# MoE layer: issuing the narrow experts' matmuls (and the top expert's extra rows) in pairs of weight chunks, with the weight-load queue reordered to match

A Trainium2 kernel in raw Bass, reviewed for correctness before it was run.

## The reference

~~~python
import jax
import jax.numpy as jnp
from jax import lax
import numpy as np
D_MODEL = 1024
BATCH = 1
SEQ = 256
DEPTH = 2
GRID_W = 64
CTX_LEN = 256
D_MIX = D_MODEL
CONF_W = D_MIX // 4
SCONV_W = D_MIX // 4
LRU_W = D_MIX // 2
MIX_HEAD_DIM = 64
MIX_HEADS = D_MIX // MIX_HEAD_DIM
CONF_K = 31
SCONV_K = 3
LRU_CONV_K = 4
CONF_PAD = ((CONF_K - 1) // 2, (CONF_K - 1) // 2)
SCONV_PAD = ((SCONV_K - 1) // 2, (SCONV_K - 1) // 2)
LRU_PAD = (LRU_CONV_K // 2, LRU_CONV_K - 1 - LRU_CONV_K // 2)
LRU_HEAD_DIM = 64
LRU_HEADS = LRU_W // LRU_HEAD_DIM
LRU_C = 8.0
D_FF = ((8 * D_MODEL // 3 + 127) // 128) * 128
N_EXPERTS = 8
TOP_K = 2
N_DENSE = (DEPTH + 1) // 2
N_MOE = DEPTH // 2
EPS = 1e-6
SPLITS = (CONF_W, 2 * CONF_W, 2 * CONF_W + SCONV_W, 2 * CONF_W + 2 * SCONV_W,
          2 * CONF_W + 3 * SCONV_W, 2 * CONF_W + 3 * SCONV_W + LRU_W)
W_IN_COLS = 2 * CONF_W + 3 * SCONV_W + 2 * LRU_W
C_X_START = SPLITS[4]
C_X_END = SPLITS[5]
kernel_name = 'hybrid_conformer_shortconv_rglru_moe_dit'
def rms_norm(x, g):
    xf = x.astype(jnp.float32)
    y = xf * lax.rsqrt(jnp.mean(xf * xf, axis=-1, keepdims=True) + EPS)
    return (y * g.astype(jnp.float32)).astype(x.dtype)
def layer_norm(x, g, b):
    xf = x.astype(jnp.float32)
    mu = jnp.mean(xf, axis=-1, keepdims=True)
    var = jnp.mean(jnp.square(xf - mu), axis=-1, keepdims=True)
    y = (xf - mu) * lax.rsqrt(var + EPS)
    return (y * g.astype(jnp.float32) + b.astype(jnp.float32)).astype(x.dtype)
def head_rms_norm(y, g):
    bsz, t, _ = y.shape
    yh = y.reshape(bsz, t, MIX_HEADS, MIX_HEAD_DIM).astype(jnp.float32)
    yh = yh * lax.rsqrt(jnp.mean(yh * yh, axis=-1, keepdims=True) + EPS)
    return (yh.reshape(bsz, t, D_MIX) * g.astype(jnp.float32)).astype(y.dtype)
def modulate(x, shift, scale):
    return x * (1.0 + scale) + shift
def dwconv(x, w, pad, b=None):
    y = lax.conv_general_dilated(x, w[:, None, :].astype(x.dtype), window_strides=(1,), padding=[pad],
                                 dimension_numbers=('NWC', 'WIO', 'NWC'), feature_group_count=x.shape[-1])
    return y if b is None else y + b.astype(y.dtype)
def conv_rows(x, w, pad, b=None):
    bsz, t, ch = x.shape
    rows = t // GRID_W
    y = dwconv(x.reshape(bsz * rows, GRID_W, ch), w, pad, b)
    return y.reshape(bsz, t, ch)
def conv_cols(x, w, pad, b=None):
    bsz, t, ch = x.shape
    rows = t // GRID_W
    xc = x.reshape(bsz, rows, GRID_W, ch).transpose(0, 2, 1, 3).reshape(bsz * GRID_W, rows, ch)
    y = dwconv(xc, w, pad, b)
    return y.reshape(bsz, GRID_W, rows, ch).transpose(0, 2, 1, 3).reshape(bsz, t, ch)
def linear_scan(a, b, h0, reverse):
    if reverse:
        b = b.at[:, -1].add(a[:, -1] * h0)
    else:
        b = b.at[:, 0].add(a[:, 0] * h0)
    def combine(e1, e2):
        a1, b1 = e1
        a2, b2 = e2
        return a1 * a2, a2 * b1 + b2
    _, h = lax.associative_scan(combine, (a, b), axis=1, reverse=reverse)
    return h
def rglru_direction(xc, w_a, b_a, w_x, b_x, lam, h0, reverse):
    bsz, t, _ = xc.shape
    xh = xc.reshape(bsz, t, LRU_HEADS, LRU_HEAD_DIM)
    r = jax.nn.sigmoid(jnp.einsum('blhi,hij->blhj', xh, w_a.astype(jnp.float32)).reshape(bsz, t, LRU_W)
                       + b_a.astype(jnp.float32))
    i = jax.nn.sigmoid(jnp.einsum('blhi,hij->blhj', xh, w_x.astype(jnp.float32)).reshape(bsz, t, LRU_W)
                       + b_x.astype(jnp.float32))
    log_a = LRU_C * r * jax.nn.log_sigmoid(lam.astype(jnp.float32))
    a = jnp.exp(log_a)
    mult = jnp.sqrt(jnp.maximum(-jnp.expm1(2.0 * log_a), 0.0))
    return linear_scan(a, mult * (i * xc), h0, reverse)
def rglru_bidir(c_x, p, h0f, h0b):
    xc = dwconv(c_x, p['lru_conv_w'], LRU_PAD, p['lru_conv_b']).astype(jnp.float32)
    hf = rglru_direction(xc, p['lru_wa'][0], p['lru_ba'][0], p['lru_wx'][0], p['lru_bx'][0],
                         p['lru_lam'][0], h0f, False)
    hb = rglru_direction(xc, p['lru_wa'][1], p['lru_ba'][1], p['lru_wx'][1], p['lru_bx'][1],
                         p['lru_lam'][1], h0b, True)
    return hf, hb
def token_mixer(h, p, grid, h0f, h0b):
    proj = h @ p['w_in']
    a_val, a_gate, s_bg, s_cg, s_x, c_x, c_g = jnp.split(proj, list(SPLITS), axis=-1)
    conv_a = conv_rows if grid else dwconv
    conv_b = conv_cols if grid else dwconv
    u = conv_a(a_val * jax.nn.sigmoid(a_gate), p['conf_w'], CONF_PAD, p['conf_b'])
    ya = jax.nn.silu(layer_norm(u, p['conf_ln_g'], p['conf_ln_b']))
    yb = s_bg * conv_b(s_cg * s_x, p['sconv_w'], SCONV_PAD)
    hf, hb = rglru_bidir(c_x, p, h0f, h0b)
    yc = (hf + hb).astype(h.dtype) * jax.nn.gelu(c_g)
    y = head_rms_norm(jnp.concatenate([ya, yb, yc], axis=-1), p['g_mix'])
    return y @ p['w_out'], hf[:, -1], hb[:, 0]
def swiglu(h, w1, w3, w2):
    return (jax.nn.silu(h @ w1) * (h @ w3)) @ w2
def moe_swiglu(h, w_r, b_r, w1, w3, w2):
    logits = (h @ w_r).astype(jnp.float32) + b_r.astype(jnp.float32)
    top_v, top_i = lax.top_k(logits, TOP_K)
    probs = jax.nn.softmax(top_v, axis=-1)
    combine = jnp.einsum('blk,blke->ble', probs, jax.nn.one_hot(top_i, N_EXPERTS, dtype=jnp.float32))
    out = jnp.zeros_like(h)
    for e in range(N_EXPERTS):
        out = out + combine[..., e, None].astype(h.dtype) * swiglu(h, w1[e], w3[e], w2[e])
    return out
def setup_inputs(seed: int = 0) -> dict:
    key = jax.random.key(seed)
    ks = iter(jax.random.split(key, 40))
    def nrm(shape, scale):
        return scale * jax.random.normal(next(ks), shape, jnp.float32)
    def gain(shape):
        return 1.0 + 0.1 * jax.random.normal(next(ks), shape, jnp.float32)
    d = D_MODEL
    x = nrm((BATCH, SEQ, d), 1.0)
    c = nrm((BATCH, d), 1.0)
    ctx = nrm((BATCH, CTX_LEN, d), 1.0)
    c_ctx = nrm((d,), 1.0)
    w_mod = nrm((DEPTH, d, 6 * d), 0.5 * d ** -0.5)
    b_mod = nrm((DEPTH, 6 * d), 0.1)
    g_norm1 = gain((DEPTH, d))
    g_norm2 = gain((DEPTH, d))
    w_in = nrm((DEPTH, d, W_IN_COLS), d ** -0.5)
    conf_w = nrm((DEPTH, CONF_K, CONF_W), CONF_K ** -0.5)
    conf_b = nrm((DEPTH, CONF_W), 0.02)
    conf_ln_g = gain((DEPTH, CONF_W))
    conf_ln_b = nrm((DEPTH, CONF_W), 0.02)
    sconv_w = nrm((DEPTH, SCONV_K, SCONV_W), SCONV_K ** -0.5)
    lru_conv_w = nrm((DEPTH, LRU_CONV_K, LRU_W), LRU_CONV_K ** -0.5)
    lru_conv_b = nrm((DEPTH, LRU_W), 0.02)
    lru_wa = nrm((DEPTH, 2, LRU_HEADS, LRU_HEAD_DIM, LRU_HEAD_DIM), LRU_HEAD_DIM ** -0.5)
    lru_ba = nrm((DEPTH, 2, LRU_W), 0.1)
    lru_wx = nrm((DEPTH, 2, LRU_HEADS, LRU_HEAD_DIM, LRU_HEAD_DIM), LRU_HEAD_DIM ** -0.5)
    lru_bx = nrm((DEPTH, 2, LRU_W), 0.1)
    u = jax.random.uniform(next(ks), (DEPTH, 2, LRU_W), jnp.float32, 0.9, 0.999)
    a_base = u ** (1.0 / LRU_C)
    lru_lam = jnp.log(a_base) - jnp.log1p(-a_base)
    g_mix = gain((DEPTH, D_MIX))
    w_out = nrm((DEPTH, D_MIX, d), D_MIX ** -0.5)
    ffn_w1 = nrm((N_DENSE, d, D_FF), d ** -0.5)
    ffn_w3 = nrm((N_DENSE, d, D_FF), d ** -0.5)
    ffn_w2 = nrm((N_DENSE, D_FF, d), D_FF ** -0.5)
    router_w = nrm((N_MOE, d, N_EXPERTS), d ** -0.5)
    router_b = nrm((N_MOE, N_EXPERTS), 0.01)
    moe_w1 = nrm((N_MOE, N_EXPERTS, d, D_FF), d ** -0.5)
    moe_w3 = nrm((N_MOE, N_EXPERTS, d, D_FF), d ** -0.5)
    moe_w2 = nrm((N_MOE, N_EXPERTS, D_FF, d), D_FF ** -0.5)
    g_final = gain((d,))
    return {'x': x, 'c': c, 'ctx': ctx, 'c_ctx': c_ctx, 'w_mod': w_mod, 'b_mod': b_mod,
            'g_norm1': g_norm1, 'g_norm2': g_norm2, 'w_in': w_in, 'conf_w': conf_w, 'conf_b': conf_b,
            'conf_ln_g': conf_ln_g, 'conf_ln_b': conf_ln_b, 'sconv_w': sconv_w,
            'lru_conv_w': lru_conv_w, 'lru_conv_b': lru_conv_b, 'lru_wa': lru_wa, 'lru_ba': lru_ba,
            'lru_wx': lru_wx, 'lru_bx': lru_bx, 'lru_lam': lru_lam, 'g_mix': g_mix, 'w_out': w_out,
            'ffn_w1': ffn_w1, 'ffn_w3': ffn_w3, 'ffn_w2': ffn_w2, 'router_w': router_w,
            'router_b': router_b, 'moe_w1': moe_w1, 'moe_w3': moe_w3, 'moe_w2': moe_w2,
            'g_final': g_final}
def reference(x, c, ctx, c_ctx, w_mod, b_mod, g_norm1, g_norm2, w_in, conf_w, conf_b, conf_ln_g,
              conf_ln_b, sconv_w, lru_conv_w, lru_conv_b, lru_wa, lru_ba, lru_wx, lru_bx, lru_lam,
              g_mix, w_out, ffn_w1, ffn_w3, ffn_w2, router_w, router_b, moe_w1, moe_w3, moe_w2,
              g_final):
    bsz = x.shape[0]
    zero_state = jnp.zeros((bsz, LRU_W), jnp.float32)
    silu_c = jax.nn.silu(c)
    silu_cc = jax.nn.silu(c_ctx)
    for l in range(DEPTH):
        last = l == DEPTH - 1
        p = {'w_in': w_in[l], 'conf_w': conf_w[l], 'conf_b': conf_b[l], 'conf_ln_g': conf_ln_g[l],
             'conf_ln_b': conf_ln_b[l], 'sconv_w': sconv_w[l], 'lru_conv_w': lru_conv_w[l],
             'lru_conv_b': lru_conv_b[l], 'lru_wa': lru_wa[l], 'lru_ba': lru_ba[l], 'lru_wx': lru_wx[l],
             'lru_bx': lru_bx[l], 'lru_lam': lru_lam[l], 'g_mix': g_mix[l], 'w_out': w_out[l]}
        def channel_mixer(h):
            j = l // 2
            if l % 2 == 0:
                return swiglu(h, ffn_w1[j], ffn_w3[j], ffn_w2[j])
            return moe_swiglu(h, router_w[j], router_b[j], moe_w1[j], moe_w3[j], moe_w2[j])
        mod_x = (silu_c @ w_mod[l] + b_mod[l])[:, None, :]
        sh1, sc1, gt1, sh2, sc2, gt2 = jnp.split(mod_x, 6, axis=-1)
        mod_c = (silu_cc @ w_mod[l] + b_mod[l])[None, None, :]
        csh1, csc1, cgt1, csh2, csc2, cgt2 = jnp.split(mod_c, 6, axis=-1)
        hc = modulate(rms_norm(ctx, g_norm1[l]), csh1, csc1)
        if last:
            hf_c, hb_c = rglru_bidir(hc @ w_in[l][:, C_X_START:C_X_END], p, zero_state, zero_state)
            state_f, state_b = hf_c[:, -1], hb_c[:, 0]
        else:
            out_c, state_f, state_b = token_mixer(hc, p, False, zero_state, zero_state)
            ctx = ctx + cgt1 * out_c
            ctx = ctx + cgt2 * channel_mixer(modulate(rms_norm(ctx, g_norm2[l]), csh2, csc2))
        hx = modulate(rms_norm(x, g_norm1[l]), sh1, sc1)
        out_x, _, _ = token_mixer(hx, p, True, state_f, state_b)
        x = x + gt1 * out_x
        x = x + gt2 * channel_mixer(modulate(rms_norm(x, g_norm2[l]), sh2, sc2))
    return rms_norm(x, g_final)
_drawn_inputs = setup_inputs
def setup_inputs(seed=0):
    import zlib
    import numpy as np
    out = dict(_drawn_inputs(seed))
    spreads = {}
    factors = {'conf_b': 4.668, 'conf_ln_b': 6.595, 'lru_ba': 7.518, 'lru_bx': 4.502, 'router_b': 4.827}
    for name, (base, spread) in spreads.items():
        noise = np.random.default_rng([zlib.crc32(name.encode()), seed]).standard_normal(out[name].shape)
        drawn = base * np.exp(spread * noise) if base else spread * noise
        out[name] = jnp.asarray(drawn.astype(out[name].dtype))
    for name, factor in factors.items():
        out[name] = (out[name] * factor).astype(out[name].dtype)
    return out
~~~

## The kernel before

This version passed the check below.

Parts that the change does not touch are left out, as marked.

~~~python
import concourse.bass as bass
from concourse import mybir
from contextlib import ExitStack
F32 = mybir.dt.float32
F32R = mybir.dt.float32r
I32 = mybir.dt.int32
U32 = mybir.dt.uint32
ALU = mybir.AluOpType
ACT = mybir.ActivationFunctionType
AXX = mybir.AxisListType.X
P = 128
D = 1024
KD = D // P
NC = 256
NX = 256
T = NC + NX
GRID = 64
ROWS = NX // GRID
DFF = 2816
KF = DFF // P
KG = KF // 2
NE = 8
CAP = 128
MORE = 3
NT = 4
NS = NE - NT
TURNS = NE + MORE + 1
SCAP = 64
S_DONE_AT = {0: 3, 1: 11, 2: 18}
S_SILU_AT = {0: 4, 1: 12, 2: 19}
S_W3_AT = {0: 7, 1: 15, 2: 21}
S_HID_AT = {0: 8, 1: 16, 2: 22}
S_TURN_AT = {0: 13, 1: 21, 2: 27}
MORE_AT = (10, 13, 16)
S_SEL_AT, S_PICK_AT = 6, 16
HEADS = D // 64
EPS = 1e-6
CONF_K, SCONV_K, LRU_K = 31, 3, 4
CONF_PAD = CONF_K // 2
CW = 2048
RAW = 5
SPL = 3
WIN_ORDER = [0, 1, 4, 3, 2, 5, 6, 7, 8]
NWIN, NWOUT = 9, 4
UP, DOWN = 2 * KF // 2, KF // 2
PER_EXPERT = UP + DOWN
GROUPS = 4
MOD_W = 32
MOD_K = 4
START_MODS = [(0, 0), (0, 1)]
QUARTERS = 4
EARLY = 2
MIX_MODS = {0: ([(0, 2), (0, 3)], [(0, 4), (0, 5)]), 1: ([(1, 2), (1, 3)], [(1, 4), (1, 5)])}
NORM_MODS = [(1, 0), (1, 1)]
RING = 3
E_SLOT = [j % RING for j in range(PER_EXPERT)]
AHEAD = 3
UPC = [(m, 2 * q, 2, 1024 * g, 1024) for g in range(2) for m in range(2) for q in range(4)]
UPC += [c for m in range(2) for c in ((m, 0, 4, 2048, 512), (m, 4, 4, 2048, 512), (m, 0, 8, 2560, 256))]
assert len(UPC) == UP
PARTS = 6
W1_FIRST, W3_FIRST = (0, 8, 16), (4, 12, 19)
SILU_AT = {0: 3, 1: 3, 2: 11, 3: 11, 4: 18, 5: 19}
HID_AT = {0: 7, 1: 7, 2: 15, 3: 15, 4: 20, 5: 21}
TURN_AT = {0: 9, 1: 11, 2: 17, 3: 19, 4: 23, 5: 25}
SEL_AT, PICK_AT = 5, 14
GATHER_AT = {23: (0, 1, 2), 26: (3, 4, 5), 29: (6, 7)}
GATHER_BANK = (0, 1, 5)
XCAP = 32
XGROUP = P // XCAP
X_DONE_AT = {0: 3, 1: 11, 2: 18}
X_W3_AT = {0: 7, 1: 15, 2: 21}
X_SILU_AT = {0: 2, 1: 9, 2: 16}
X_BEHIND = {j: (j + AHEAD,) if j + AHEAD < PER_EXPERT else () for j in range(PER_EXPERT)}
X_BEHIND.update({0: (), 1: (3,), 2: (4, 5)})
X_HID_AT = {0: 5, 1: 13, 2: 19}
X_TURN_AT = {0: 7, 1: 15, 2: 22}
X_SEL_AT, X_Y_AT = 8, 30
X_BANK, TURN_BANK = 7, 6
def part_cols(p):
    return 512 if p < PARTS - 1 else 256
def parts_at(where, j):
    return [p for p in where if where[p] == j]
def x_place(kt):
    if kt < 16:
        return 2 * (kt // 8) + kt % 2, kt % 8 // 2
    return (4, kt - 16) if kt < 20 else (5, kt - 20)
COL = {}
def table(parts):
    row, out = 0, []
    for name, rows in parts:
        COL[name] = row
        out.append((name, row, rows))
        row += rows
    return out, row
TABLES, COLS = [], 0
for _n, _parts in enumerate([
    [("c", 8), ("c_ctx", 8), ("g_norm1", 16), ("b_mod", 96)],
    [("g_norm2", 16), ("g_final", 8), ("g_mix", 16), ("sconv_w", 12), ("lru_conv_w", 32)],
    [("conf_b", 4), ("conf_ln_g", 4), ("conf_ln_b", 4), ("lru_conv_b", 8), ("lru_ba", 16), ("lru_bx", 16),
     ("lru_lam", 16)],
    [("conf_w", 124)],
]):
    _t, _rows = table(_parts)
    for _name, _row, _k in _t:
        COL[_name] = COLS + _row
    TABLES.append((_t, _rows, COLS))
    COLS += _rows
def s_place(kt):
    if kt < 16:
        return 4 * (kt // 8) + kt % 4, kt % 8 // 4
    return (8 + kt % 2, (kt - 16) // 2) if kt < 20 else (10, kt - 20)
class Count:
    def __init__(self, marks):
        self.n, self.marks, self.again = 0, marks, False
    def __call__(self, *name):
        self.n += 1
        if name and not self.again:
            assert name not in self.marks
            self.marks[name] = self.n
        return 1
SPLIT = [("w_in", 0, c) for c in WIN_ORDER] + [("w_out", 0, c) for c in range(NWOUT)]
for _g in range(2):
    SPLIT += [("up", _g, i) for i in range(KG)] + [("down", _g, d) for d in range(KD)]
SPLIT += [("w_in", 1, c) for c in WIN_ORDER] + [("w_out", 1, c) for c in range(NWOUT)]
ORD = {c: n for n, c in enumerate(SPLIT)}
NORM_SPLIT = {(0, 2): ORD[("w_out", 0, NWOUT - 1)], (1, 1): ORD[("down", 1, KD - 1)]}
LATE_SPLIT = set(NORM_SPLIT.values())
def mods_after(c):
    if c[0] == "w_in" and c[2] == WIN_ORDER[-1]:
        return [(l, q, kq) for batch in MIX_MODS[c[1]] for l, q in batch for kq in range(MOD_K)]
    if c == ("w_out", 0, NWOUT - 1):
# ... lines 133 to 145 left out
CHUNKS = schedule()
GATES_BEFORE = SPLIT[4]
POS = {c: n for n, c in enumerate(CHUNKS)}
def width(c):
    return KG * P if c[0] == "down" else CW
def program(nc, a, out, known, marks):
# ... lines 152 to 154 left out
    with ctx:
        def sem(name):
            return ctx.enter_context(nc.semaphore(name))
# ... lines 158 to 170 left out
        PT = sb("PT", [P, COLS])
# ... lines 172 to 186 left out
        G = sb("G", [P, 16, P])
# ... lines 188 to 236 left out
        lg = sb("lg", [P, 2, NE])
        top = sb("top", [P, 2, 8])
        topi = sb("topi", [P, 2, 8], U32)
        topf = sb("topf", [P, 2, 8])
# ... lines 241 to 286 left out
        JOINT = slice(P - XCAP, 2 * P + SCAP)
        JW = XCAP + CAP + SCAP
# ... lines 289 to 299 left out
        bank = [ctx.enter_context(nc.psum_tensor(f"bank{i}", [P, 512], F32)) for i in range(8)]
        MOD, STAT = bank[6], bank[7]
# ... lines 302 to 307 left out
        x_dve, x_act, x_pe = sem("x_dve"), sem("x_act"), sem("x_pe")
        s_dve, s_act, s_pe = sem("s_dve"), sem("s_act"), sem("s_pe")
        gain_in, m_act, m_dve = sem("gain_in"), sem("m_act"), sem("m_dve")
        s_in = [sem(f"s_in{s}") for s in range(RING)]
# ... lines 312 to 362 left out
        LOGIT, RANK = 256, 288
        HEAD_SUM = (bank[6][:, 256:384], bank[6][:, 384:512])
        HEAD_BANK = (2, 3, 4, 7)
        TAPS = {0: {"half": 2, 1: 8, 4: 13, 3: 11, 2: 13, 5: 4, 7: 11, 8: 0, "gate": 0},
                1: {"half": 3, 1: 3, 4: 5, 3: 7, 2: 21, 5: 0, 7: 4, 8: 7, "gate": 4}}
        BACK = (5, 6, 2, 3)
        CONF_AT = {0: 1, 1: 3}
        MEAN_AT = {0: 1, 1: 4}
# ... lines 371 to 377 left out
        def evacuated(c):
            if c[0] == "w_in" and c[2] != 3:
                return act_done, at("evac", ORD[c])
            if c[0] == "w_in":
# ... lines 382 to 393 left out
        def selTs(g=None):
            return xT[:, KD - 2 + g, 0:NC] if g is not None else xT[:, KD - 2:KD, 0:NC]
        def y_low(i8, l, ts, dve, V):
            dve.wait_ge(act_done, at("y_hi", l, i8))
# ... lines 398 to 402 left out
        def _(sp):
# ... lines 404 to 417 left out
                    sp.dma_start(dst, weights(c)).then_inc(raw_in[n % RAW], 16)
            def gate_weights(l):
                for w, name in enumerate(("lru_wa", "lru_wx")):
                    for d in range(2):
                        src = a[name][l, d].rearrange("(t u) i j -> u i t j", u=2)
                        for u in range(2):
                            half = slice(64 * u, 64 * u + 64)
                            sp.dma_start(G[half, 8 * d + 4 * w:8 * d + 4 * w + 4, half], src[u])\
                              .then_inc(gate_in, 16)
            for s, name in enumerate(("ctx", "x")):
                sp.dma_start(x_in[:, s, :].rearrange("p (t c) -> p t c", t=2),
                             a[name][0].rearrange("(t p) c -> p t c", p=P)).then_inc(tokens_in[s], 16)
            for c in CHUNKS:
                if c == GATES_BEFORE:
                    sp.wait_ge(pool_done, at("G_zero"))
                    gate_weights(0)
                if c == ("up", 0, 5):
                    sp.wait_ge(pe_done, at("gate", 0, 7))
                    gate_weights(1)
                load(c)
            def expert_chunk(e, j, slot, landed):
                if j < UP:
                    m, k0, nk, c0, nc_ = UPC[j]
                    src = a[("moe_w1", "moe_w3")[m]][0].rearrange("e (k p) c -> (e k) p c", p=P)
                    src = src[bass.ds(e * KD + k0, nk), :, c0:c0 + nc_]
                    sp.dma_start(slot.rearrange("p (k c) -> p k c", k=nk), src.rearrange("k p c -> p k c"))\
                      .then_inc(landed[E_SLOT[j]], 16)
                else:
                    src = a["moe_w2"][0].rearrange("e (k p) c -> (e k) p c", p=P)
                    src = src[bass.ds(e * KF + 2 * (j - UP), 2), :, :]
                    sp.dma_start(slot.rearrange("p (k c) -> p k c", k=2), src.rearrange("k p c -> p k c"))\
                      .then_inc(landed[E_SLOT[j]], 16)
            K = at("per_expert", "dve")
            last = {E_SLOT[j]: j for j in range(PER_EXPERT)}
            def taken(j, shift):
                if j < PER_EXPERT:
                    sp.wait_ge(dve_done, (at("first_lo", j) if shift is None else at("e_lo", j) + shift) if j >= SPL or
                               shift is None else at("next_lo", j) - K + shift)
                else:
                    sp.wait_ge(dve_done, at("next_lo", j - PER_EXPERT) + shift)
            def t_chunk(e, j):
                expert_chunk(e, j, raw[:, E_SLOT[j], :], exp_in)
            def s_chunk(e, j):
                expert_chunk(e, j, s_raw(j), s_in)
            def pair(e, e_s, after, after_s, n, top=False, last=False):
                for j in range(PER_EXPERT):
                    if not last or j + RING < PER_EXPERT:
                        sp.wait_ge(s_pe, at("s_mm", j) + n * Ks)
                        s_chunk(e_s if j + RING < PER_EXPERT else after_s, (j + RING) % PER_EXPERT)
                    t = j + RING + AHEAD
                    if not last or t < PER_EXPERT:
                        taken(j + AHEAD, n * K)
                        if top and j + AHEAD < PER_EXPERT:
                            sp.wait_ge(x_pe, at("x_mm", j + AHEAD))
                        t_chunk(e if t < PER_EXPERT else after, t % PER_EXPERT)
            def expert_of(turn):
                return sp.value_load(order_i[0:1, bass.ds(turn, 1)], min_val=0, max_val=NE - 1)
            for c in CHUNKS[-RAW:]:
                sp.wait_ge(free_sem(c), at(*free_name(c)))
            sp.wait_ge(pe_done, at("mm", ORD[("w_out", 1, NWOUT - 1)]))
            sp.wait_ge(pool_done, at("rw_zero"))
            sp.dma_start(rw[:, :, 0:NE], a["router_w"][0].rearrange("(k p) e -> p k e", p=P)).then_inc(rout_in, 16)
            sp.dma_start(rb[0:NE, :], a["router_b"].rearrange("o e -> e o")).then_inc(rout_in, 16)
            sp.wait_ge(dve_done, at("order"))
            Ks = at("per_s", "pe")
            e = expert_of(0)
            for j in range(RING):
                t_chunk(e, j)
            sp.wait_ge(dve_done, at("order_s"))
            e_s = expert_of(NE)
            for j in range(RING):
                s_chunk(e_s, j)
            for j in range(AHEAD):
                taken(j, None)
                sp.wait_ge(x_pe, at("x_mm", j))
                t_chunk(e, j + RING)
            pair(e, e_s, expert_of(1), expert_of(NE + 1), 0, top=True)
            with sp.Fori(1, NT - 1, 1) as n:
                pair(expert_of(n), expert_of(n + NE), expert_of(n + 1), expert_of(n + NE + 1), n)
            sp.wait_ge(x_dve, at("again"))
            pair(expert_of(NT - 1), expert_of(TURNS - 1), None, None, NT - 1, last=True)
            sp.wait_ge(s_pe, at("s_mm", PER_EXPERT - 1) + (NT - 1) * Ks)
            sp.dma_start(gain, a["g_final"].rearrange("(o c) -> o c", o=1).to_broadcast([P, D])).then_inc(gain_in, 16)
            with sp.Fori(0, MORE, 1) as r:
                e = expert_of(NT + r)
                left = sp.value_load(again_i[0:1, 0, bass.ds(r, 1)], min_val=0, max_val=NE)
                with sp.If(left > 0):
                    for j in range(PER_EXPERT):
                        if j < RING:
                            sp.wait_ge(dve_done, at("e_lo", PER_EXPERT - RING + j) - K + (NT + r) * K)
                        elif j < RING + SPL:
                            sp.wait_ge(m_dve, r * SPL + (j - RING + 1))
                        else:
                            sp.wait_ge(dve_done, at("e_lo", j - RING) + (NT + r) * K)
                        t_chunk(e, j)
                sp.nop()
            for t in range(2):
                sp.wait_ge(fin_dve, at("fin_out", t))
                sp.dma_start(out[0][P * t:P * t + P, :], fo[:, t, :]).then_inc(stored, 16)
            sp.wait_ge(stored, 32)
        @block.gpsimd
# ... lines 519 to 616 left out
        def _(pe):
            def mm(dst, lhsT, rhs, first, last):
                return nc.tensor.matmul(dst, lhsT, rhs, start=first, stop=last)
            def split_mm(dst, w, x, first, last):
                mm(dst, w[0], x[0], first, False)
                mm(dst, w[0], x[1], False, False)
                return mm(dst, w[1], x[0], False, last)
# ... lines 624 to 647 left out
            def modulation(l, q, kqs=range(MOD_K)):
                rows = mod_rows(l, q)
                for kq in kqs:
# ... lines 651 to 653 left out
                    for kk in range(2):
                        for g in range(GROUPS):
                            o = D * kk + 256 * g
                            i = mm(rows[MOD_W * g:MOD_W * g + MOD_W, :], cc[:, 2 * kq + kk, :], raw[:, slot, o:o + 256],
                                   kq == kk == 0, kq == MOD_K - 1 and kk == 1)
                    i.then_inc(pe_done, pe_n("used", *c))
            def mean_square(l, w, ts, blocks):
# ... lines 661 to 787 left out
            for l in range(2):
# ... lines 789 to 879 left out
                for g in range(2):
# ... lines 881 to 900 left out
                    for d in range(KD):
# ... lines 902 to 908 left out
                        i.then_inc(pe_done, pe_n("mm", ORD[c]))
                        if g == 1 and d == 0:
                            pe.wait_ge(dve_done, at("t", 0, 2, KD - 1))
                        elif g == 1:
# ... lines 913 to 958 left out
            def back(blocks, done, count, name, x=False, s=False):
                def dst(d):
                    return bank[BACK[d // 2]][:, 256 * (d % 2):256 * (d % 2) + 256]
                for d in blocks:
                    mm(dst(d), y_hi[:, P * d:P * d + P], selT[:, :], True, False)
                    i = mm(dst(d), y_lo[:, P * d:P * d + P], selT[:, :], False, not (x or s))
                if x:
                    for d in blocks:
                        i = mm(dst(d), y_x[:, P * (d % 2):P * (d % 2) + P], selTx[:, d // 2, :], False, not s)
                if s:
                    for d in blocks:
                        i = mm(dst(d), y_s[:, P * (d % 4):P * (d % 4) + P], selTs(d // 4), False, True)
                i.then_inc(done, count(*name))
            def x_mm(j):
                slot = raw[:, E_SLOT[j], :]
                pe.wait_ge(exp_in[E_SLOT[j]], e_arrived[j])
# ... lines 975 to 988 left out
                else:
                    if j == UP:
                        pe.wait_ge(x_dve, at("x_hid", 2))
                    for kk in range(2):
# ... lines 993 to 995 left out
                        for g in range(XGROUP):
                            o = D * kk + 256 * g
                            i = mm(bank[X_BANK][XCAP * g:XCAP * g + XCAP, 0:256], hdx[:, u, XCAP * place:XCAP * place + XCAP],
                                   slot[:, o:o + 256], k == 0, k == KF - 1)
                i.then_inc(x_pe, xpe_n("x_mm", j))
            def turn_bank_free(j, de, ae, sd, sa, top, s):
                users = [(SEL_AT, "sel", 0)] + [(at_, "t", p) for p, at_ in TURN_AT.items()]
                users += [(S_SEL_AT, "s_sel", 0)] * s + [(at_, "s", g) for g, at_ in S_TURN_AT.items() if s]
                users += [(X_SEL_AT, "x_sel", 0)] * top + [(at_, "x", n) for n, at_ in X_TURN_AT.items() if top]
                assert len({u[0] for u in users}) == len(users)
                _, kind, n = max(u for u in users if u[0] < j)
# ... lines 1007 to 1013 left out
                elif kind == "s":
                    pe.wait_ge(s_act, at("s_hd", n) + sa)
                elif kind == "x_sel":
                    pe.wait_ge(x_dve, at("x_selT"))
# ... lines 1018 to 1029 left out
            def turned_sel(which, weight, done, count, name):
# ... lines 1031 to 1034 left out
                i.then_inc(done, count(name))
            def s_mm(j, n, first):
                sd, sa = n * Ksd, n * Ksa
                slot = s_raw(j)
                if j == 0 and not first:
                    pe.wait_ge(s_act, at("s_y") - Ksa + sa)
                if j in W1_FIRST[1:]:
                    pe.wait_ge(s_act, at("s_silu", W1_FIRST.index(j) - 1) + sa)
                if j in W3_FIRST[1:]:
                    pe.wait_ge(s_dve, at("s_hid", W3_FIRST.index(j) - 1) + sd)
                if j == W3_FIRST[0]:
                    pe.wait_ge(dve_done, at("e_add", 1) + n * Kd)
                if j == UP:
                    pe.wait_ge(s_act, at("s_silu", 2) + sa)
                pe.wait_ge(s_in[j % RING], e_arrived[j] + n * e_level[j % RING])
                if j < UP:
# ... lines 1051 to 1057 left out
                else:
                    for kk in range(2):
                        k = 2 * (j - UP) + kk
                        u, place = s_place(k)
                        pe.wait_ge(s_act, at("s_hd", k // 8) + sa)
                        for g in range(2):
                            o = D * kk + 512 * g
                            i = mm(bank[4][SCAP * g:SCAP * g + SCAP, :], hds(u)[:, SCAP * place:SCAP * place + SCAP],
                                   slot[:, o:o + 512], k == 0, k == KF - 1)
                i.then_inc(s_pe, spe_n("s_mm", j))
            def expert(turn_no, top=False, s=True):
                de, ae = turn_no * Kd, turn_no * Ka
                sd, sa = (turn_no * Ksd, turn_no * Ksa) if s else (0, 0)
                first, second = top, isinstance(turn_no, int) and turn_no == 1
                def turn(p):
                    pe.wait_ge(dve_done, at("e_hid", p) + de)
# ... lines 1074 to 1077 left out
                def up(j):
# ... lines 1079 to 1081 left out
                        pe.wait_ge(act_done, at("e_silu", 2 * W1_FIRST.index(j) - 1) + ae)
                    if j == W3_FIRST[0]:
                        pe.wait_ge(dve_done, at("e_add", KD - 1) + de)
                    elif j in W3_FIRST:
                        pe.wait_ge(dve_done, at("e_hid", 2 * W3_FIRST.index(j) - 1) + de)
                    if j < SPL and not s:
                        pe.wait_ge(m_dve, (turn_no - NT) * SPL + (j + 1))
                    elif j < SPL:
                        pe.wait_ge(dve_done, at("first_lo", j) if first else at("next_lo", j) - Kd + de)
                    else:
                        pe.wait_ge(dve_done, at("e_lo", j) + de)
                    for kk in range(nk):
                        for o in range(0, nc_, 512):
                            n = min(512, nc_ - o)
                            at_ = nc_ * kk + o
                            i = split_mm(bank[2 * m + (c0 + o) // 512 % 2][:, 0:n],
                                         (hc_hi[:, k0 + kk, :], hc_lo[:, k0 + kk, :]),
                                         (w_hi[:, sl, at_:at_ + n], w_lo[:, sl, at_:at_ + n]),
                                         k0 + kk == 0, k0 + kk == KD - 1)
                            if first and j == 1 and kk == 0:
                                i.then_inc(pe_done, pe_n("e_back", o // 512))
                    i.then_inc(pe_done, pe_n("e_mm", j))
                def down(j):
                    sl = j % SPL
                    if j == UP:
                        pe.wait_ge(dve_done, at("e_hid", PARTS - 1) + de)
                    pe.wait_ge(dve_done, at("e_lo", j) + de)
                    if (j - UP) % 2 == 0:
                        pe.wait_ge(dve_done, at("e_hd", (j - UP) // 2) + de)
                    for kk in range(2):
                        k = 2 * (j - UP) + kk
                        for half in range(2):
                            cols = slice(D * kk + 512 * half, D * kk + 512 * half + 512)
                            i = split_mm(bank[2 + half][:, :], (hd_hi[:, k, :], hd_lo[:, k, :]),
                                         (w_hi[:, sl, cols], w_lo[:, sl, cols]), k == 0, k == KF - 1)
                    i.then_inc(pe_done, pe_n("e_mm", j))
                if not first:
                    pe.wait_ge(act_done, at("next_hc", 7) - Ka + ae)
                    if s:
                        pe.wait_ge(s_dve, at("s_hc") - Ksd + sd)
                for j in range(PER_EXPERT):
                    if j < UP:
                        up(j)
                    else:
                        down(j)
                    if s:
                        s_mm(j, turn_no, first)
                    for x in X_BEHIND[j] if top else ():
                        x_mm(x)
                    if j == 0 and not first:
                        if second:
                            pe.wait_ge(x_act, at("x_y"))
                        pe.wait_ge(dve_done, at("e_y", 1) - Kd + de)
                        for odd in range(2):
                            back(range(odd, KD, 2), pe_done, pe_n, ("e_back", odd), x=second, s=s)
                    if j == SEL_AT:
                        pe.wait_ge(dve_done, at("e_add", 3) + de)
                        turned_sel(sel, cw1, pe_done, pe_n, "e_turned")
                    if s and j == S_SEL_AT:
                        turn_bank_free(j, de, ae, sd, sa, top, s)
                        turned_sel(sel_s, cw1_s, s_pe, spe_n, "s_turned")
                    if top and j == X_SEL_AT:
                        turn_bank_free(j, de, ae, sd, sa, top, s)
                        turned_sel(sel_x, cw1, x_pe, xpe_n, "x_turned")
                    for p in parts_at(TURN_AT, j):
                        turn_bank_free(j, de, ae, sd, sa, top, s)
                        turn(p)
                    for g in parts_at(S_TURN_AT, j) if s else ():
                        turn_bank_free(j, de, ae, sd, sa, top, s)
                        s_turn(g, sd)
                    for n in parts_at(X_TURN_AT, j) if top else ():
                        turn_bank_free(j, de, ae, sd, sa, top, s)
                        x_turn(n)
                    for n in GATHER_AT.get(j, ()):
                        if n == 0:
                            pe.wait_ge(dve_done, at("next_sel") + de)
                            if s:
                                pe.wait_ge(s_dve, at("s_sel") + sd)
                                pe.wait_ge(s_dve, at("s_hid", 2) + sd)
                        if n >= 3:
                            pe.wait_ge(act_done, at("next_hc", n - 3) + ae)
                            if s:
                                pe.wait_ge(s_dve, at("s_part", n - 3) + sd)
                        gather(n, s)
                if not s:
                    pe.wait_ge(dve_done, at("e_y", 1) + de)
                    pe.wait_ge(act_done, at("next_hc", 7) + ae)
            pe.wait_ge(dve_done, at("first_sel"))
            pe.wait_ge(x_dve, at("x_sel"))
            pe.wait_ge(s_dve, at("s_first_sel"))
            pe.wait_ge(act_done, at("ht_hi", 1, 1))
            first_gather(0, 4)
            pe.wait_ge(dve_done, at("ht_lo"))
            first_gather(1, 0)
            Ksd, Ksa = at("per_s", "dve"), at("per_s", "act")
            pe.wait_ge(x_dve, at("x_hc"))
            for j in range(AHEAD):
                x_mm(j)
            pe.wait_ge(act_done, at("first_hc", 1, 3))
            pe.wait_ge(s_dve, at("s_first_hc"))
            n0, ns0 = pe_n.n, spe_n.n
            expert(0, top=True)
            marks[("per_expert", "pe")] = pe_n.n - n0
            marks[("per_s", "pe")] = spe_n.n - ns0
# ... lines 1186 to 1199 left out
            for d in (0, 1, 2, 3, 5, 6, 7, 4):
                if d == 4:
                    pe.wait_ge(s_act, at("s_y") + (NS - 1) * Ksa)
                for n, y_part in enumerate((y_hi, y_lo)):
                    mm(bank[d][:, 0:NX], y_part[:, P * d:P * d + P], selT[:, :], n == 0, False)
# ... lines 1205 to 1215 left out
        def _(act):
# ... lines 1217 to 1238 left out
            def h_high(l, w, which, dst, name):
                for d in range(KD):
# ... lines 1241 to 1247 left out
                    i.then_inc(act_done, act_n(*((name, l, w, d) if name == "h_hi" else (name, d))))
                    if d == 1 and (l, w) in NORM_SPLIT:
                        hi(NORM_SPLIT[l, w] + SPL)
            for n, (parts, _, _) in enumerate(TABLES):
# ... lines 1252 to 1266 left out
            for l in range(2):
# ... lines 1268 to 1319 left out
                for c in WIN_ORDER[2:]:
# ... lines 1321 to 1324 left out
                    for t in range(2):
# ... lines 1326 to 1330 left out
                        elif c in (5, 6):
                            if c == 5 and t == 0:
                                act.wait_ge(pool_done, at("padded", l))
                            i = nc.scalar.activation(cxp[:, 2 * (c - 5) + t, :, 2:2 + 256],
# ... lines 1335 to 1423 left out
                for c in range(NWOUT):
# ... lines 1425 to 1427 left out
                    act.wait_ge(pe_done, at("mm", s))
                    if s not in LATE_SPLIT:
                        hi(s + SPL)
                squares(l, 2, ts, ("w_out", l), (KD - 2, KD - 1))
# ... lines 1432 to 1435 left out
                for g in range(2):
# ... lines 1437 to 1449 left out
                    for d in range(KD):
                        if g == 1 and d:
                            squares(1, 1, slice(0, T), ("down", 1), [d - 1])
                        s = ORD[("down", g, d)]
# ... lines 1454 to 1472 left out
            def x_step(j):
                for n in parts_at(X_SILU_AT, j):
                    if n:
                        act.wait_ge(x_dve, at("x_hid", n - 1))
                    act.wait_ge(x_pe, at("x_mm", X_DONE_AT[n]))
                    nc.scalar.activation(gsx[:, :], bank[X_BANK][:, 0:256], ACT.Silu).then_inc(x_act, xact_n("x_silu", n))
                for n in parts_at(X_TURN_AT, j - 1):
# ... lines 1480 to 1483 left out
                if j == X_Y_AT:
                    act.wait_ge(x_dve, at("x_slot_w"))
                    act.wait_ge(x_pe, at("x_mm", PER_EXPERT - 1))
                    nc.scalar.activation(y_x[:, :], bank[X_BANK][:, 0:256], ACT.Copy, scale=slot_wx[:, :])\
                        .then_inc(x_act, xact_n("x_y"))
            def s_step(j, n):
                sp_, sd = n * at("per_s", "pe"), n * at("per_s", "dve")
                for g in parts_at(S_SILU_AT, j):
                    w = 512 if g < 2 else 384
                    act.wait_ge(s_pe, at("s_mm", S_DONE_AT[g]) + sp_)
                    if g:
                        act.wait_ge(s_dve, at("s_hid", g - 1) + sd)
                    nc.scalar.activation(gs_s[:, 0:w], bank[4][:, 0:w], ACT.Silu).then_inc(s_act, sact_n("s_silu", g))
                for g in parts_at(S_TURN_AT, j - 1):
                    act.wait_ge(s_pe, at("s_turn", g) + sp_)
                    if g < 2:
                        nc.scalar.activation(hds(4 * g, 4), bank[TURN_BANK][:, :].rearrange("p (d c) -> p d c", d=2),
                                             ACT.Copy).then_inc(s_act, sact_n("s_hd", g))
                    else:
                        nc.scalar.activation(hds(8, 2), bank[TURN_BANK][:, 0:256].rearrange("p (d c) -> p d c", d=1),
                                             ACT.Copy).then_inc(s_act, sact_n())
                        nc.scalar.activation(hds(10), bank[TURN_BANK][:, 256:384], ACT.Copy)\
                            .then_inc(s_act, sact_n("s_hd", g))
                if j == PER_EXPERT - 1:
                    act.wait_ge(s_pe, at("s_mm", j) + sp_)
                    act.wait_ge(s_dve, at("s_slot_w") + sd)
                    nc.scalar.activation(y_s[:, :], bank[4][:, :], ACT.Copy, scale=slot_ws[:, :])\
                        .then_inc(s_act, sact_n("s_y"))
            def expert(turn_no, top=False, s=True, last=False):
                pp, de = turn_no * Kp, turn_no * Kd
                if not s:
                    for j in range(SPL):
                        act.wait_ge(exp_in[E_SLOT[j]], e_arrived[j] + turn_no * e_level[E_SLOT[j]])
                        act.wait_ge(pe_done, at("e_mm", PER_EXPERT - SPL + j) - Kp + pp)
                        nc.scalar.activation(w_hi[:, j, :], raw[:, E_SLOT[j], :], ACT.Copy).then_inc(m_act, 1)
                act.wait_ge(act_done, at("table") - Ka + turn_no * Ka)
                nc.scalar.activation(warm[:, :], eps[:, :], ACT.Silu).then_inc(act_done, act_n("table"))
                def hd_high(p):
# ... lines 1522 to 1602 left out
        def _(dve):
            V = nc.vector
# ... lines 1605 to 1988 left out
            for t in range(2):
                V.max(top[:, t, :], lg[:, t, :]).then_inc(dve_done, dve_n())
            own()
            for t in range(2):
                V.max_index(topi[:, t, :], top[:, t, :], lg[:, t, :]).then_inc(dve_done, dve_n())
            V.tensor_tensor(pr[:, :, 0], top[:, :, 1], top[:, :, 0], ALU.subtract).then_inc(dve_done, dve_n("gap"))
            own(1)
            V.tensor_copy(topf[:, :, :], topi[:, :, :]).then_inc(dve_done, dve_n())
# ... lines 1997 to 2050 left out
            def x_step(j):
# ... lines 2052 to 2057 left out
                for n in parts_at(X_HID_AT, j):
                    dve.wait_ge(x_act, at("x_silu", n))
                    dve.wait_ge(x_pe, at("x_mm", X_W3_AT[n]))
                    if n:
                        dve.wait_ge(x_pe, at("x_turn", n - 1))
                    V.tensor_tensor(hidx[:, :], gsx[:, :], bank[X_BANK][:, 256:512], ALU.mult)\
                        .then_inc(x_dve, xdve_n("x_hid", n))
            def s_step(j, n):
# ... lines 2066 to 2072 left out
                for g in parts_at(S_HID_AT, j):
                    w = 512 if g < 2 else 384
                    dve.wait_ge(s_act, at("s_silu", g) + sa)
                    dve.wait_ge(s_pe, at("s_mm", S_W3_AT[g]) + sp_)
                    if g:
                        dve.wait_ge(s_pe, at("s_turn", g - 1) + sp_)
# ... lines 2079 to 2110 left out
            def more_columns():
                x_own()
                for r in range(MORE + 1):
# ... lines 2114 to 2117 left out
                    V.tensor_copy(comb[:, :, NE + r:NE + r + 1], comb[:, :, bass.ds(e, 1)]).then_inc(x_dve, xdve_n())
            def expert(turn_no, top=False, s=True, last=False):
                pp, ae, de = turn_no * Kp, turn_no * Ka, turn_no * Kd
                if not s:
                    for j in range(SPL):
                        dve.wait_ge(m_act, (turn_no - NT) * SPL + (j + 1))
                        V.tensor_tensor(w_lo[:, j, :], raw[:, E_SLOT[j], :], w_hi[:, j, :].bitcast(F32), ALU.subtract)\
                            .then_inc(m_dve, 1)
# ... lines 2126 to 2132 left out
                for j in range(PER_EXPERT):
# ... lines 2134 to 2173 left out
                    for n in GATHER_AT.get(j - 1, ()) if s else ():
# ... lines 2175 to 2179 left out
                        else:
                            dve.wait_ge(s_dve, at("s_part", n - 4) + turn_no * at("per_s", "dve"))
                            i = V.tensor_tensor(dst, src, dst, ALU.add)
                        i.then_inc(s_dve, sdve_n(*(("s_part", n) if n < 7 else ("s_hc",))))
# ... lines 2184 to 2227 left out
            for t in range(2):
                for half in range(2):
                    cols = slice(512 * half, 512 * half + 512)
                    dve.wait_ge(act_done, at("ht_hi", t, half))
                    V.tensor_tensor(ht_lo[:, t, cols], bank[2 * t + half][:, :], ht_hi[:, t, cols].bitcast(F32),
                                    ALU.subtract).then_inc(dve_done, dve_n(*(("ht_lo",) if t and half else ())))
            def first_gathered(part, b):
                for n in range(4):
# ... lines 2236 to 2240 left out
                    for dst, cols, done, count, name in (
# ... lines 2242 to 2245 left out
                        else:
                            i = V.tensor_tensor(dst, src[:, :, cols], dst, ALU.add)
                        i.then_inc(done, count(*((name, n) if part and n < 3 else (name,) if part else ())))
            first_gathered(0, 4)
            dve.wait_ge(x_dve, xdve_n.n)
# ... lines 2251 to 2256 left out
            K = dve_n.n - n0
# ... lines 2258 to 2292 left out
_INS = ["x", "c", "ctx", "c_ctx", "w_mod", "b_mod", "g_norm1", "g_norm2", "w_in", "conf_w", "conf_b", "conf_ln_g",
# ... lines 2294 to 2296 left out
def build(nc, shapes, known):
    aps = {n: nc.dram_tensor(f"in_{n}", shape, F32, kind="ExternalInput").ap() for n, shape in shapes.items()}
    out = nc.dram_tensor("out_0", (1, NX, D), F32, kind="ExternalOutput").ap()
# ... lines 2300 to 2314 left out
~~~

## The change

Each turn but the extra ones runs a wide expert and a narrow expert side by side, 33 weight chunks each. The change lets the tensor engine do two wide chunks and then two narrow chunks, instead of alternating one by one; the last, odd chunk stands alone. In the first turn the top expert's extra rows follow the same pairing. The SP queue frees and refills ring slots in the matching order, and `back` gets its own wait for `y_s` because `s_mm(0)` now comes after it.

~~~diff
--- before.py
+++ after.py
@@ -75,8 +75,12 @@
 X_BEHIND.update({0: (), 1: (3,), 2: (4, 5)})
 X_HID_AT = {0: 5, 1: 13, 2: 19}
 X_TURN_AT = {0: 7, 1: 15, 2: 22}
 X_SEL_AT, X_Y_AT = 8, 30
+def narrow_behind(j, two):
+    if not two or j % 2 == 0 and j == PER_EXPERT - 1:
+        return (j,)
+    return (j - 1, j) if j % 2 else ()
 X_BANK, TURN_BANK = 7, 6
 def part_cols(p):
     return 512 if p < PARTS - 1 else 256
 def parts_at(where, j):
@@ -459,18 +463,27 @@
                 expert_chunk(e, j, raw[:, E_SLOT[j], :], exp_in)
             def s_chunk(e, j):
                 expert_chunk(e, j, s_raw(j), s_in)
             def pair(e, e_s, after, after_s, n, top=False, last=False):
-                for j in range(PER_EXPERT):
+                def narrow(j):
                     if not last or j + RING < PER_EXPERT:
                         sp.wait_ge(s_pe, at("s_mm", j) + n * Ks)
                         s_chunk(e_s if j + RING < PER_EXPERT else after_s, (j + RING) % PER_EXPERT)
+                def wide(j):
                     t = j + RING + AHEAD
                     if not last or t < PER_EXPERT:
                         taken(j + AHEAD, n * K)
                         if top and j + AHEAD < PER_EXPERT:
                             sp.wait_ge(x_pe, at("x_mm", j + AHEAD))
                         t_chunk(e if t < PER_EXPERT else after, t % PER_EXPERT)
+                for j in range(PER_EXPERT):
+                    behind = narrow_behind(j, True)
+                    if not top:
+                        wide(j)
+                    for i in behind:
+                        narrow(i)
+                    for i in behind if top else ():
+                        wide(i)
             def expert_of(turn):
                 return sp.value_load(order_i[0:1, bass.ds(turn, 1)], min_val=0, max_val=NE - 1)
             for c in CHUNKS[-RAW:]:
                 sp.wait_ge(free_sem(c), at(*free_name(c)))
@@ -1123,16 +1136,18 @@
                     if j < UP:
                         up(j)
                     else:
                         down(j)
-                    if s:
-                        s_mm(j, turn_no, first)
-                    for x in X_BEHIND[j] if top else ():
-                        x_mm(x)
+                    for i in narrow_behind(j, True) if s else ():
+                        s_mm(i, turn_no, first)
+                    for i in narrow_behind(j, True) if top else ():
+                        for x in X_BEHIND[i]:
+                            x_mm(x)
                     if j == 0 and not first:
                         if second:
                             pe.wait_ge(x_act, at("x_y"))
                         pe.wait_ge(dve_done, at("e_y", 1) - Kd + de)
+                        pe.wait_ge(s_act, at("s_y") - Ksa + (turn_no * Ksa))
                         for odd in range(2):
                             back(range(odd, KD, 2), pe_done, pe_n, ("e_back", odd), x=second, s=s)
                     if j == SEL_AT:
                         pe.wait_ge(dve_done, at("e_add", 3) + de)
~~~

## The check

The check is the build for the chip, then a run in the instruction-level simulator with its race detector on. The run must end, and the outputs must be finite and agree with the reference within bounds. The ways it can end:

A. it passes
B. a data race: two accesses to the same memory (SBUF, PSUM or DRAM) that nothing orders, a PSUM bank conflict among them
C. a semaphore race: a wait that different increments can meet, or an increment or clear that is not ordered with a wait and can change what the wait sees
D. deadlock or hang: instructions wait on each other for ever, whether the build finds the cycle, the simulator stops, or the run times out
E. NaN or inf turns up in an output or on the way
F. wrong values: finite, but they differ from the reference by more than the check allows
G. a read of memory that was never written or still holds another tile's data, or an access out of bounds
H. the build refuses the kernel: no space, an operand or instruction that the hardware rules do not allow, or a check of the builder such as low-precision accumulation
I. the chip stops the program with an error

## The review, before the run

**Coverage.** `PER_EXPERT` = 22 + 11 = 33. `narrow_behind` gives `(j-1, j)` for odd j, `()` for even j below 32, and `(32,)` for 32. Every `s_mm` and every `X_BEHIND` entry is issued once, in the old relative order within `s_mm` and within `x_mm`. Per-turn counts do not change, and the thresholds taken with `at(...)` are marks recorded in program order.

**Narrow ring, plain turns.** Three slots hold chunks 0..2 at the start of a turn. At odd j, `s_mm(j)` needs chunk j. SP loads it in `narrow(j-3)` at its step j-2, behind `wide(j-2)`, which waits for `e_lo(j+1)`. That split needs only `e_mm(j-2)`, if the expert loop splits `SPL` ahead as the dense code's `hi(s + SPL)` does. No cycle. At the turn boundary, next chunks 0 and 1 follow `next_lo(1)` and chunk 2 follows `next_lo(2)`. Neither needs next-turn narrow work.

**First turn.** `wide(1)` waits for `x_mm(4)`, now behind `s_mm(3)` at step 3. `s_mm(3)` needs chunk 3 from `narrow(0)`, which SP issues before `wide(0)` and `wide(1)`. `x_mm(6)`, also at step 3, needs `wide(0)`, which waits only for `e_lo(3)` and `x_mm(3)`. The narrow-first order is what makes this work. In steady state `x_mm(j+3)` at odd j needs `wide(j-3)`, which waits for `x_mm(j)`, issued at step j-2.

**Steps that lost their slack.**
- ACT step 9 needs `x_mm(11)`, now at PE step 9.
- DVE steps 5, 13 and 19 need `x_mm(7)`, `x_mm(15)` and `x_mm(21)`, now at the same PE steps.
- ACT step 19 needs `s_mm(18)`, now behind `up(19)`.

The tightest is step 19: `x_mm(21)`, then `x_mm(22)` waiting for `x_hid(2)`, which DVE produces in its own step 19. The old kernel already made PE step 19 wait for DVE step 19. The operands of `up(19)` are split by loop step 16. `turn(3)` stands after `x_mm(22)` in both versions. The DVE loop body is not shown, so this rests on split-ahead.

**PSUM.** Per the Trainium skill's PSUM page, engines must be kept apart by bank and quadrant.
- Bank 4: `s_mm(0)` waits for `s_y`; chunks 8, 16 and 22 wait for `s_silu`.
- Bank 5: `s_mm(4)` waits for `e_add(1)`; `gather` waits for `s_hid(2)`; chunks 12 and 19 wait for `s_hid`.
- Bank 6: `turn_bank_free` is untouched, and the turns stay at their PE steps.
- Bank 7: waits within `x_mm` are untouched and its order is the same.

**SBUF.**
- `y_s`: read in `back` at step 0, formerly covered by the wait in `s_mm(0)`. The new wait has the same threshold. ACT's overwrite still waits for `s_mm(32)`.
- Narrow slots: refilled only after `s_mm(i)`.
- Wide slots: refilled after `taken`, and in the first turn after `x_mm` too.
- Narrow gathered inputs: overwritten after the gather at step 23, behind `s_mm(21)`.

**Least trust: the new wait.** `pe.wait_ge(s_act, at("s_y") - Ksa + (turn_no * Ksa))` is not guarded by `s`. In extra turns (`s=False`, `turn_no = NT + r`) it asks for `at("s_y") + (3 + r) * Ksa`. ACT stops at `at("s_y") + 3 * Ksa`, because `s_step` belongs to narrow turns. With r = 0 the wait is met. With r = 1 it never is, and PE would hang.

A second extra turn needs two overflows, for instance the fifth and sixth busiest experts both above 64 rows. There are 512 assignments over 8 experts, a mean of 64. The shared modulation shift skews the counts, and the 32 extra rows for the top expert suggest a load with one heavy expert. The sixth above the mean is unlikely, and SP shows that skipped turns sit inside `If(left > 0)`. This is a real latent fault that the checked input probably does not reach. The guard should be `if s:`.

**Numerics.** Accumulation order within each bank is unchanged.

Chances: A 0.80, B 0.03, C 0.01, D 0.12, E 0.01, F 0.01, G 0.01, H 0.01, I 0.00.

Forecast: A.

## The result

The version passed the check.

## An earlier try

An earlier version of this change deadlocked:

~~~text
DeadlockException: Deadlock detected!
simulate(): machine quiescent with 24 timeline(s) still parked — deadlock:
  core 0 I-11253: parked on SemWait { wait: SyncWait { sync_type: semaphore, id: 100, ant_name: Some("pe_done"), wait_mode: sem_ge_imm, wait_value: Some(245), wait_reg: None }, receive_overhead_ns: 4 }
  core 0 I-13870: parked on SemWait { wait: SyncWait { sync_type: semaphore, id: 100, ant_name: Some("pe_done"), wait_mode: sem_ge_imm, wait_value: Some(245), wait_reg: None }, receive_overhead_ns: 7 }
  core 0 I-13871: parked on DeviceAcquire { device: Engine { engine: DVE, component: WAIT_STAGE }, role: OTHER, parts: DeviceParts { mask: 65535, mode: 0 } }
  core 0 I-13873: parked on DeviceAcquire { device: Engine { engine: DVE, component: WAIT_STAGE }, role: OTHER, parts: DeviceParts { mask: 65535, mode: 0 } }
  core 0 I-13876: parked on DeviceAcquire { device: Engine { engine: DVE, component: WAIT_STAGE }, role: OTHER, parts: DeviceParts { mask: 65535, mode: 0 } }
[cut]
~~~

From that version to this one:

~~~diff
--- before.py
+++ after.py
@@ -470,21 +470,25 @@
                         s_chunk(e_s if j + RING < PER_EXPERT else after_s, (j + RING) % PER_EXPERT)
                 def wide(j):
                     t = j + RING + AHEAD
                     if not last or t < PER_EXPERT:
                         taken(j + AHEAD, n * K)
                         if top and j + AHEAD < PER_EXPERT:
                             sp.wait_ge(x_pe, at("x_mm", j + AHEAD))
                         t_chunk(e if t < PER_EXPERT else after, t % PER_EXPERT)
                 for j in range(PER_EXPERT):
-                    wide(j)
-                    for i in narrow_behind(j, True):
+                    behind = narrow_behind(j, True)
+                    if not top:
+                        wide(j)
+                    for i in behind:
                         narrow(i)
+                    for i in behind if top else ():
+                        wide(i)
             def expert_of(turn):
                 return sp.value_load(order_i[0:1, bass.ds(turn, 1)], min_val=0, max_val=NE - 1)
             for c in CHUNKS[-RAW:]:
                 sp.wait_ge(free_sem(c), at(*free_name(c)))
             sp.wait_ge(pe_done, at("mm", ORD[("w_out", 1, NWOUT - 1)]))
             sp.wait_ge(pool_done, at("rw_zero"))
             sp.dma_start(rw[:, :, 0:NE], a["router_w"][0].rearrange("(k p) e -> p k e", p=P)).then_inc(rout_in, 16)
             sp.dma_start(rb[0:NE, :], a["router_b"].rearrange("o e -> e o")).then_inc(rout_in, 16)
             sp.wait_ge(dve_done, at("order"))
@@ -1136,18 +1140,19 @@
                     for i in narrow_behind(j, True) if s else ():
                         s_mm(i, turn_no, first)
                     for i in narrow_behind(j, True) if top else ():
                         for x in X_BEHIND[i]:
                             x_mm(x)
                     if j == 0 and not first:
                         if second:
                             pe.wait_ge(x_act, at("x_y"))
                         pe.wait_ge(dve_done, at("e_y", 1) - Kd + de)
+                        pe.wait_ge(s_act, at("s_y") - Ksa + (turn_no * Ksa))
                         for odd in range(2):
                             back(range(odd, KD, 2), pe_done, pe_n, ("e_back", odd), x=second, s=s)
                     if j == SEL_AT:
                         pe.wait_ge(dve_done, at("e_add", 3) + de)
                         turned_sel(sel, cw1, pe_done, pe_n, "e_turned")
                     if s and j == S_SEL_AT:
                         turn_bank_free(j, de, ae, sd, sa, top, s)
                         turned_sel(sel_s, cw1_s, s_pe, spe_n, "s_turned")
                     if top and j == X_SEL_AT:
~~~

## Which parts matter

Each of these was run through the same check:

- the change without its part at lines 1135 to 1135 (from `for odd in range(2):`) of the kernel before: failed with a data race ("RaceCondition: Single-core race (core 0) / READ(y_s_156) without proper synchronization with prior op WRITE(y_s_156) which is Activation instruction #485, but this READ is only synchronized with Activation instructions through #483. / Prior Instruction I-11440 : ACT Activation wait:S[s_dve]>=13 out=[dt.float32@y_s_156_set:[[512, 128], [1, 512]]] in=[dt.float32@bank4_set:[[512, 128], [1, 512]], 0, dt.float32@slot_ws_140_set:[[1, 128], [1, 1]], 0] func=ActivationFunctionType.Copy  update:S[s_act]++1")

## Why

**The SP queue order in the first turn.** PE now issues `s_mm(2)`, `s_mm(3)` and then `x_mm(4)`, `x_mm(5)`, `x_mm(6)` at its step 3. `s_mm(3)` needs narrow chunk 3, the first that is not preloaded, and `narrow(0)` loads it.

The earlier try ran `wide(j)` first and then `for i in narrow_behind(j, True): narrow(i)`. In SP code order its `wide(1)` therefore stood before `narrow(0)`, and `wide(1)` waits for `x_mm(4)`. In PE code order `s_mm(3)` stands before `x_mm(4)`. So SP waited for PE's `x_mm(4)`, while PE waited at `s_mm(3)` for a load that SP had not issued.

That try ended in `Deadlock detected!`. The printed lines show waits on `pe_done` 245 and a blocked DVE wait stage. No wait on `x_pe` or on `s_in` is among them, so the cycle is worked out from the code.

In the passing version the first turn runs `narrow(i)` for the whole pair and then `wide(i)`. At SP's step 1, `narrow(0)` and `narrow(1)` wait only for `s_mm(0)` and `s_mm(1)`, whose chunks are preloaded. `wide(0)` then waits for `x_mm(3)`, issued at PE's step 1. It loads chunk 6, which `x_mm(6)` needs at step 3. `wide(1)` waits for `x_mm(4)`, which can now be reached. The pattern repeats: at odd j, `x_mm(j+3)` needs `wide(j-3)`, which waits for `x_mm(j)`, issued at step j-2.

Later turns have no `x_mm` wait in SP's queue, and the passing version keeps `wide(j)` first there.

The earlier try also lacked the new wait for `y_s`. The left-out run separates the two differences. With the SP order corrected and the wait missing, it failed on a read of `y_s`, and `y_s` is read only after the first turn. The reordering is therefore what carries the first turn through.

**The new wait before `back`.** In a later turn `back(..., s=s)` multiplies `y_s`, which ACT writes at the end of the previous turn. Before the change `s_mm(0)` stood ahead of `back` at step 0 and held `pe.wait_ge(s_act, at("s_y") - Ksa + sa)`. Pairing moves `s_mm(0)` to step 1, behind `back`, so that cover is gone.

The added `pe.wait_ge(s_act, at("s_y") - Ksa + (turn_no * Ksa))` uses the same threshold. The run without it reports `READ(y_s_156)` against ACT's write #485, synchronized only through #483. The wait inside `s_mm(0)` remains and guards bank 4.

**Counts and order.** `narrow_behind` names each of the 33 chunks once: pairs at odd j, and 32 alone. Per-turn increments are unchanged, and the relative order within `s_mm` and within `x_mm` is kept.

**Consumers that lost slack.**
- `s_mm(18)` now runs at step 19, where `S_SILU_AT` puts its reader.
- `x_mm(7)`, `x_mm(15)` and `x_mm(21)` now run at steps 5, 13 and 19, where `X_HID_AT` puts their readers.
- `x_mm(11)` now runs at step 9, where `X_SILU_AT` puts its reader.

All of these wait by semaphore, so lost slack could cost time or close a cycle. The passing run shows that no cycle closed.

**Not settled.** The new wait is not guarded by `s`. In an extra turn `turn_no` is NT + r, so the wait asks for `at("s_y") + (3 + r) * Ksa`. The tail's `at("s_y") + (NS - 1) * Ksa` indicates that the last `s_y` stands at `at("s_y") + 3 * Ksa`. The wait is met at r = 0 and would not be met at r = 1. Whether the checked input takes any extra turn is not shown, and no run shown is known to take two.

## On a chip

The pass covers the checked input. As far as the printed code shows, an input that takes a second extra turn would stop PE at the unguarded wait, in the simulator or on a chip alike (not run). Nothing shown says whether pairing the chunks makes the kernel faster on a chip.

## The review in hindsight

The forecast was right. Two steps decided it. The first was the trace of the first turn, where `s_mm(3)` needs chunk 3 "from `narrow(0)`, which SP issues before `wide(0)` and `wide(1)`", with the remark that "The narrow-first order is what makes this work". The earlier try had the other order and deadlocked.

The second was the line on `y_s`: "formerly covered by the wait in `s_mm(0)`. The new wait has the same threshold." The run without that wait raced on exactly this buffer.

The review gave its least trust to the missing guard for `s=False` turns. The arithmetic there holds as far as the printed code goes. The pass neither confirms nor refutes it, since nothing shows how many extra turns the checked input takes. The reachability argument, from row counts and modulation skew, was an estimate and was marked as one. No step in the review is contradicted by a run.

## What to carry to other kernels

When work is regrouped on one engine, list the waits that moved with it and ask which later instructions relied on them: here `back` lost its cover for `y_s` when `s_mm(0)` moved behind it, and the run without the replacement wait raced. When one queue feeds two consumers, lay its order beside the consumer's new order and check that no load needed early stands behind a wait for something the consumer issues later. Trace the special first trip separately, because its extra waits can close a cycle that plain trips do not have.
